# A change to a kernel

A Trainium2 kernel in raw Bass. Each change is traced through the code before it is run; then its result is given, and at the end why.

## The inputs

From the reference program:

~~~python
D_MODEL = 2048
BATCH = 1
SEQ = 256
DEPTH = 1
PLE_DIM = 256
N_HEADS = 16
HEAD_DIM = 128
D_ATTN = N_HEADS * HEAD_DIM
D_RNN = ((4 * D_MODEL // 3 + 255) // 256) * 256
N_RNN_BLOCKS = 16
RNN_BLOCK = D_RNN // N_RNN_BLOCKS
CONV_WIDTH = 4
LRU_C = 8.0
D_FF = ((8 * D_MODEL + 3 * 256 - 1) // (3 * 256)) * 256
Q_BLOCK = 128
EPS = 1e-6
IN_WIDTHS = (D_RNN, D_RNN, D_ATTN, D_ATTN, D_ATTN, D_MODEL, D_MODEL)
D_IN = sum(IN_WIDTHS)
IN_SPLIT_POINTS = tuple(int(v) for v in np.cumsum(IN_WIDTHS)[:-1])
DEPTH_2 = 2
D_MIX = D_MODEL
A_HEADS = 4
A_HEAD_DIM = 128
A_QK_HALF = A_HEAD_DIM // 2
D_A = A_HEADS * A_HEAD_DIM
B_HEADS = 8
B_HEAD_DIM = 128
D_B = B_HEADS * B_HEAD_DIM
DILATED_PATTERNS = ((128, 1), (512, 4), (2048, 16))
D_C = D_MIX - D_A - D_B
CONV_WIDTH_2 = 31
BLOCK = 128
N_BUCKETS = 32
MAX_DISTANCE = 2048
N_ATTN_HEADS = A_HEADS + B_HEADS
ALPHA = (2 * DEPTH_2) ** 0.25
BETA = (8 * DEPTH_2) ** -0.25
EPS_2 = 1e-5
D_IN_2 = sum(IN_SIZES)
def setup_inputs(seed=0):
    out = dict(first_inputs(seed))
    for name, value in second_inputs(seed + 1).items():
        if name != "x":
            out[name + "_2"] = value
    return out
def setup_inputs(seed=0):
    import zlib
    import numpy as np
    out = dict(_drawn_inputs(seed))
    spreads = {}
    factors = {'g_mix': 5.259,
     'b_rg_a': 8.0,
     'b_rg_x': 8.0,
     'q_gain': 8.0,
     'k_gain': 8.0,
     'g_ffn': 4.262,
     'g_ple': 27.907,
     'diff_lambda_2': 6.755,
     'diff_head_gain_2': 43.367,
     'conv_b_2': 8.0,
     'conv_ln_g_2': 41.856,
     'conv_ln_b_2': 38.124}
    for name, (base, spread) in spreads.items():
        noise = np.random.default_rng([zlib.crc32(name.encode()), seed]).standard_normal(out[name].shape)
        drawn = base * np.exp(spread * noise) if base else spread * noise
        out[name] = __import__('jax').numpy.asarray(drawn.astype(out[name].dtype))
    for name, factor in factors.items():
        out[name] = (out[name] * factor).astype(out[name].dtype)
    return out
~~~

## The kernel

This version passes the check below. Parts that the changes do not touch are left out, as marked.

~~~python
import numpy as np
from contextlib import ExitStack
from collections import namedtuple
import concourse.bass as bass
from concourse import mybir
STOP = None
P = 128
T = 256
NB = T // P
D = 2048
DC = D // P
RNN = 2816
RC = RNN // P
# ... lines 14 to 19 left out
COLS = 256
SLOTS = 4
UK = 4
NBUCK = 32
HEADS2 = 12
CONVC = 4
# ... lines 26 to 51 left out
def shape_constants():
    eye = np.eye(P, dtype=np.float32)
    after = np.tril(np.ones((P, P), np.float32), -1)
    ones = np.ones((P, P), np.float32)
    flip = np.ascontiguousarray(eye[:, ::-1])
    before = np.triu(np.ones((P, P), np.float32), 1)
    keep = np.concatenate([before, ones, before], 1)
# ... lines 59 to 67 left out
class Counts:
    def __init__(self, eng, who, turns, real):
        self.eng, self.who, self.turns, self.real = eng, who, turns, real
        self.n, self.per, self.var, self.first, self.loops = {}, {}, None, 0, 0
# ... lines 72 to 85 left out
    def next(self, key, m=1, mul=1):
        self.add(key, m)
        return self.value(key, mul=mul)
    def loop(self, first, last, body):
# ... lines 90 to 96 left out
        self.per = self.turns.get(name, {})
        self.first = first
        with self.eng.Fori(first, last) as i:
            self.var = i
            body(i)
        self.var = None
        met = {k: v - start.get(k, 0) for k, v in self.n.items()}
        assert not self.real or met == {k: self.per.get(k, 0) for k in met}, (name, met, self.per)
        self.turns[name] = met
# ... lines 106 to 113 stand in the diff
    def units(self):
        return [(k, min(UK, self.K - k)) for k in range(0, self.K, UK)][self.part]
class Phase:
    def __init__(self, name, n, body, fresh=None):
        self.name, self.n, self.body, self.fresh = name, n, body, fresh or {}
def each_unit(K):
    return {0: [min(UK, K - k) // 2 for k in range(0, K, UK)]}
def gate_tiles():
    strips, users = [], [[] for _ in range(RC)]
# ... lines 123 to 131 left out
def program(nc, A, turns, real):
# ... lines 133 to 138 left out
    with ctx:
# ... lines 140 to 144 left out
        XRES = sb("XRES", [P, DC, T])
        XH = sb("XH", [P, DC, 2 * T], fr)
# ... lines 147 to 149 left out
        MIX = sb("MIX", [P, DC, T])
        F = sb("F", [P, RC * T])
        RT = sb("RT", [P, 16 * T])
        G = sb("G", [P, 2, 2, T])
        TT = sb("TT", [P, 2, 2, T])
        MATS = sb("MATS", [P, 4 * P])
        VEC = sb("VEC", [P, VEC_N])
        RINV = sb("RINV", [P, T])
        DER = sb("DER", [P, 128])
        PG = ctx.enter_context(nc.psum_tensor("PG", [P, 4, 512], fp))
        PX = ctx.enter_context(nc.psum_tensor("PX", [P, 4, 512], fp))
        strip_dram = nc.dram_tensor("bias_strip", [HEADS2, 384], fp).ap()
        IDENT, AFTER, ONES, FLIP = (MATS[:, P * i:P * i + P] for i in range(4))
        Fv = F[:, :]
        XC = F[:, :].rearrange("p (c t) -> p c t", t=T)
        RTc = RT[:, :].rearrange("p (c t) -> p c t", t=T)
        Gf = G[:, :, :, :].rearrange("p a b t -> p a (b t)")
        Tf = TT[:, :, :, :].rearrange("p a b t -> p a (b t)")
        def vec(name, i=0, m=1):
            at = VEC_AT[name] + i
            return VEC[:, at:at + m] if isinstance(at, int) else VEC[:, bass.ds(at, m)]
        EPS_AP, EPS2_AP = EPS, EPS2
# ... lines 172 to 179 stand in the diff
        CB = RT[:, 12 * T:16 * T].rearrange("p (c t) -> p c t", t=T)
        D_HBA, D_HBX, D_SP, D_NSP, D_QG, D_HG, D_NLAM, D_RED = 0, 22, 44, 66, 88, 89, 91, 93
        D_SS, D_MS, D_R, D_LN = 118, 120, 122, 124
        def der(at, m=1):
            return DER[:, at:at + m]
        QR = F[:, 0:1024].rearrange("p (a n) -> p a n", a=2)
        SQ2 = F[:, 1024:2048].rearrange("p (a n) -> p a n", a=2)
        V = F[:, 2048:2560].rearrange("p (a n) -> p a n", a=4)
        L = F[:, 2560:3328].rearrange("p (a n) -> p a n", a=2)
        SP = F[:, 3328:4096].rearrange("p (a n) -> p a n", a=2)
        T1 = F[:, 4096:4864].rearrange("p (a n) -> p a n", a=2)
        W = F[:, 4864:5632].rearrange("p (a n) -> p a n", a=2)
        KEEP = RT[:, 1024:1408]
        PT = (MIX[:, 5, :], F[:, 4608:4608 + T])
# ... lines 194 to 196 left out
        SG = F[:, 1024:1536]
        SQa = F[:, 1536:2048]
        HCW = 32 + T
        HC = MIX[:, 0:5, :].rearrange("p c t -> p (c t)")[:, 0:CONVC * HCW].rearrange("p (c t) -> p c t", t=HCW)
        CA = MIX[:, 6:10, :]
# ... lines 202 to 213 left out
        TA, TX, AA, TE = (AL[:, 8192 + 768 * q:8192 + 768 * q + 768].rearrange("p (c t) -> p c t", t=T)
                          for q in range(4))
        MIXf = MIX[:, :, :].rearrange("p c t -> p (c t)")
        OUTV = MIXf.rearrange("p (b d) -> p b d", b=NB)
        AB = RT[:, 0:HEADS2 * T].rearrange("p (h t) -> p h t", t=T)
        def wv(ap):
            return ap.rearrange("(c p) n -> p c n", p=P)
        w_in = wv(A["w_in"][0])
        w_rnn, w_att, w_o = wv(A["w_rnn_out"][0]), wv(A["w_attn_out"][0]), wv(A["w_o"][0])
        w_gu, w_dn = wv(A["w_ffn_gu"][0]), wv(A["w_ffn_down"][0])
        w_pg, w_pp = wv(A["w_ple_gate"][0]), wv(A["w_ple_proj"][0])
# ... lines 225 to 242 stand in the diff
        phases.append(Phase("g_r_last", 1, seq(w_in, DC, RNN + 10 * COLS, XH, 1)))
        phases.append(Phase("rnn_out", 4, seq(w_rnn, RC, 0, YH), each_unit(RC)))
        phases.append(Phase("tables", 0, []))
        phases.append(Phase("w_o", 4, seq(w_o, DC, 0, XH), each_unit(DC)))
        at = 0
        for h, K in enumerate(FF_PARTS):
            gu = []
            for m in range(2):
                gu.append(Group(w_gu, DC, P * at + COLS * m, 2 * COLS, YH))
                gu.append(Group(w_gu, DC, FF + P * at + COLS * m, 2 * COLS, YH))
            phases.append(Phase(f"gu{h}", K // 4, gu, each_unit(DC) if h == 0 else None))
            width = 2 if h == 0 else 4
# ... lines 255 to 280 left out
        if STOP:
            names = [p.name for p in phases]
            phases = phases[:names.index(STOP) + 1]
# ... lines 284 to 290 left out
        pool_units, at = {}, 0
# ... lines 292 to 297 left out
        def split_ahead(split, ahead, ph, i, j):
# ... lines 299 to 301 left out
            if len(grp.units()) == 1:
                following = next_group(ph, i, j)
                if following:
                    split(following, slice(0, 1))
                    ahead[0] = 1
        NAMES = ["raw0", "raw1", "raw2", "raw3",
                 "hi", "lo",
                 "unit",
                 "evac",
                 "op",
# ... lines 312 to 317 stand in the diff
                 "dve",
                 "scores",
                 "later",
                 "rms",
# ... lines 322 to 343 left out
        x_sems = [s.x_in0, s.x_in1, s.x_in2, s.x_in3]
# ... lines 345 to 348 left out
        def pair(X, i):
            return X[:, 2 * i:2 * i + 2, :] if isinstance(i, int) else X[:, bass.ds(2 * i, 2), :]
        def hi2(X, i, base=0):
            if isinstance(i, int):
                return X[:, base + 2 * i:base + 2 * i + 2, 0:T]
            return X[:, bass.ds(2 * i + base, 2), 0:T]
        def lo2(X, i, base=0):
# ... lines 356 to 362 stand in the diff
                    A[name].rearrange("a (c p) -> (a c) p", p=P)
                at = 0
                while at < rows:
# ... lines 366 to 388 stand in the diff
                        .then_inc(raw_sems[u % SLOTS], 16)
                    c.add("unit")
            for ph in phases:
# ... lines 392 to 404 stand in the diff
        @block.gpsimd
        def _(pool):
            def low_part(u):
                slot = u % SLOTS
                pool.wait_ge(s.hi, u + 1)
                if u:
                    pool.wait_ge(s.lo, u)
# ... lines 412 to 417 stand in the diff
                    pool.wait_ge(s.evac, GATES_FROM)
                if i >= 8:
                    pool.wait_ge(s.bd, last_user[i - 8] + 1)
                nc.gpsimd.memset(BDS[:, i % 8, :, :], 0.0).then_inc(s.wiped, 1)
                pool.wait_ge(s.wiped, i + 1)
                for n, r0, r1 in pieces:
                    at = RB * n - P * j0
                    for m, w in enumerate((A["w_rg_a"], A["w_rg_x"])):
                        pool.dma_start(BDS[r0 - P * i:r1 - P * i, i % 8, m, at:at + RB],
                                       w[0, n, r0 - RB * n:r1 - RB * n, :]).then_inc(strip_sems[i % 8], 16)
            for n in range(RC // 2):
                pool.wait_ge(s.evac, GROUPS_BEFORE_G_R + n + 1)
                par = (GROUPS_BEFORE_G_R + n) % 2
                nc.gpsimd.tensor_tensor(pair(XC, n), pair(XC, n), G[:, par, :, :], ALU.mult).then_inc(s.gh, 1)
                pool.wait_ge(s.gh, n + 1)
            pool.wait_ge(s.tpd, TPD_STRIP)
            pool.dma_start(strip_dram, MIXf[0:HEADS2, 3500:3884]).then_inc(s.strip, 16)
            pool.wait_ge(s.strip, 16)
            for h in range(HEADS2):
                rows = strip_dram[h, :]
# ... lines 438 to 442 left out
            for l in range(2 if not STOP else 0):
                pool.wait_ge(s.glu, l + 1)
                for tap in range(TAPS2 - POOL_TAPS, TAPS2):
                    for h in range(2):
                        opening = tap == TAPS2 - POOL_TAPS
                        for ch in (2 * h, 2 * h + 1):
                            to = CB[:, ch, :] if opening else PT[ch % 2]
                            ins = nc.gpsimd.tensor_scalar(to, HC[:, ch, tap + 2:tap + 2 + T],
# ... lines 451 to 453 left out
                        ins.then_inc(s.taps, 1)
                        pool.wait_ge(s.taps, n)
                        if not opening:
                            for ch in (2 * h, 2 * h + 1):
                                ins = nc.gpsimd.tensor_tensor(CB[:, ch, :], CB[:, ch, :], PT[ch % 2], ALU.add)
                            n += 1
                            ins.then_inc(s.taps, 1)
# ... lines 461 to 469 left out
        def _(act):
            c = Counts(act, "act", turns, real)
            def done(ins):
                ins.then_inc(s.achain, 1)
                act.wait_ge(s.achain, c.next("achain"))
            def split(grp, some=slice(None)):
                for k, nk in grp.units()[some]:
                    u = c.n.get("unit", 0)
                    act.wait_ge(raw_sems[u % SLOTS], c.value("unit", SLOTS, div=SLOTS, mul=16))
                    if u >= SLOTS:
                        act.wait_ge(s.unit, c.value("unit", 1 - SLOTS))
# ... lines 481 to 483 left out
            def evacuated():
                act.wait_ge(s.evac, c.next("evac"))
            def from_dve():
                act.wait_ge(s.dve, c.next("dve"))
# ... lines 488 to 512 left out
            def a_w():
                from_dve()
                nc.scalar.activation(W, T1, ACT.Exp).then_inc(s.act, 1)
# ... lines 516 to 542 left out
            def post_gate_a(i, j, at):
                if at == 0 and j == 0:
                    a_soft()
                if at == 0 and j == 1:
                    a_w()
                if at == 0 and j == 2:
                    a_o(7)
# ... lines 550 to 555 stand in the diff
                    .then_inc(s.act, 1)
                act.wait_ge(s.act, c.next("act"))
            def lru_step(j):
                chunks = list(range(3 * j, min(3 * j + 3, RC)))
                if j:
                    from_dve()
# ... lines 562 to 591 left out
            def post_rnn_out(i, j):
                evacuated()
                from_dve()
                nc.scalar.activation(hi2(XH, 2 * i + j), pair(MIX, 2 * i + j), ACT.Copy).then_inc(s.act, 1)
                act.wait_ge(s.act, c.next("act"))
            def post_fold(n):
                evacuated()
                from_dve()
                nc.scalar.activation(two(SQP), pair(XRES, n), ACT.Square).then_inc(s.act, 1)
                act.wait_ge(s.act, c.next("act"))
                split_pair(YH, n)
            def two(ap):
                return ap.rearrange("p (c t) -> p c t", t=T)
            def preload_ln():
                nc.scalar.activation(der(D_LN), ONES[:, 0:1], ACT.Ln)
            def inverse_rms(ms, r, ss, width, eps):
                done(nc.scalar.activation(r, ss, ACT.Ln, scale=1.0 / width, bias=eps))
                if ms is not None:
                    nc.scalar.activation(ms, ss, ACT.Identity, scale=1.0 / width, bias=eps)
                nc.scalar.activation(r, r, ACT.Exp, scale=-0.5).then_inc(s.act, 1)
                act.wait_ge(s.act, c.next("act"))
            def first_high(h):
                for q in (2 * h, 2 * h + 1):
                    act.wait_ge(s.tp, q + 1)
                    if q == 0:
                        from_dve()
                    for e in range(2):
                        last = nc.scalar.activation(XH[:, 2 * q + e, 0:T], PX[:, q % 4, T * e:T * e + T], ACT.Copy,
# ... lines 620 to 625 stand in the diff
                for b in range(NB):
                    at = D * b + D // 2 * h
                    last = nc.scalar.activation(MIXf[:, at:at + D // 2], Fv[:, at:at + D // 2], ACT.Square,
                                                accum_out=der((D_SS, D_R)[h] + b))
                return last
            def first_inverse(last):
                done(last)
                for b in range(NB):
# ... lines 634 to 637 left out
                nc.scalar.activation(der(D_R, NB), der(D_R, NB), ACT.Exp, scale=-0.5).then_inc(s.act, 1)
# ... lines 639 to 643 left out
            def tables():
                act.wait_ge(s.op, OPS_MIX)
                act.dma_start(MIXf[0:NBUCK, 3072:3072 + HEADS2], A["rel_bias_2"]).then_inc(s.tab, 16)
                act.dma_start(MIXf[0:NBUCK, 3100:3484], A["c_onehot"]).then_inc(s.tab, 16)
                act.dma_start(MIXf[0:HEADS2, 3500:3884], A["c_add"]).then_inc(s.tab, 16)
                act.dma_start(RT[:, 3072:3584].rearrange("p (b d) -> p b d", b=NB),
                              A["p"][0, 0].rearrange("(b p) d -> p b d", p=P)).then_inc(s.p_in, 16)
            def p_high():
                act.wait_ge(s.tp, TP_P)
                nc.scalar.activation(hi2(YH, 0, base=DC), two(PX[:, 1, :]), ACT.Copy).then_inc(s.act, 1)
# ... lines 654 to 666 left out
            def post_ple(i, j):
# ... lines 668 to 674 left out
                nc.scalar.activation(hi2(XH, 2 * i + j), pair(XRES, 2 * i + j), ACT.Copy).then_inc(s.act, 1)
# ... lines 676 to 707 left out
            def diff_high(m):
                from_dve()
                nc.scalar.activation(hi2(YH, m), two(OA), ACT.Copy).then_inc(s.act, 1)
                act.wait_ge(s.act, c.next("act"))
            def dil_out(i):
                from_dve()
                nc.scalar.activation(hi2(YH, i, base=4), two(OA), ACT.Copy).then_inc(s.act, 1)
# ... lines 715 to 776 left out
            def post_out(n):
                evacuated()
                from_dve()
                if isinstance(n, int) and n == 2:
                    nc.scalar.activation(SQ6, XRES[:, 0:6, :], ACT.Square).then_inc(s.act, 1)
                    act.wait_ge(s.act, c.next("act"))
                elif isinstance(n, int) and n == DC // 2 - 1:
                    nc.scalar.activation(two(SQP), pair(XRES, n), ACT.Square).then_inc(s.sq, 1)
                    act.wait_ge(s.sq, c.next("sq"))
                else:
                    nc.scalar.activation(two(SQP), pair(XRES, n), ACT.Square).then_inc(s.act, 1)
                    act.wait_ge(s.act, c.next("act"))
            def ln(l):
# ... lines 790 to 792 left out
                for q in range(8):
                    from_dve()
                    for e in range(2):
                        ch = 2 * q + e
                        last = nc.scalar.activation(XRES[:, ch, :], TT[:, q % 2, e, :], ACT.Identity,
                                                    bias=vec("ln_b_2", 16 * l + ch))
                    if l == 0:
                        done(last)
                        nc.scalar.activation(hi2(XH, q), pair(XRES, q), ACT.Copy).then_inc(s.act, 1)
                        act.wait_ge(s.act, c.next("act"))
                    else:
# ... lines 804 to 818 stand in the diff
                for l in range(2):
                    nc.scalar.activation(der(D_HG + l), vec("diff_head_gain_2", l), ACT.Copy, scale=1.0 - LAM_INIT[l])
                done(nc.scalar.activation(der(D_SP, RC), vec("lru_lambda", 0, RC), ACT.Abs))
                done(nc.scalar.activation(der(D_SP, RC), der(D_SP, RC), ACT.Exp, scale=-1.0))
                nc.scalar.activation(der(D_SP, RC), der(D_SP, RC), ACT.Ln, bias=1.0).then_inc(s.act, 1)
                act.wait_ge(s.act, c.next("act"))
                from_dve()
                nc.scalar.activation(der(D_RED, 4), der(D_RED, 4), ACT.Exp).then_inc(s.act, 1)
                act.wait_ge(s.act, c.next("act"))
            def post(name):
                return {
# ... lines 830 to 836 stand in the diff
                    "gu0": lambda i, j: post_gu(i, j, 0), "gu1": lambda i, j: post_gu(i, j, 1),
                    "gu2": lambda i, j: post_gu(i, j, 2),
                    "down0": post_plain, "down1": post_plain, "down2": lambda i, j: post_fold(4 * i + j), "ple": post_ple, "conf": post_conf, "dil": post_dil, "diffa": post_diffa, "diffb": post_diffb,
                    "outa": post_outa, "outb": lambda i, j: post_out(2 * i + (j + 2)),
                }.get(name) or post(name[:-1])
            between = {"tables": tables, "ln0": lambda: ln(0), "ln1": lambda: ln(1)}
            pending, later, ahead = [], [derive], [0]
            for ph in phases:
                if ph.name in between:
                    pending.append(between[ph.name])
                    continue
                fn, J = post(ph.name), len(ph.body)
                for j, grp in enumerate(ph.body):
                    if later:
# ... lines 851 to 858 stand in the diff
                    else:
                        split_ahead(split, ahead, ph, 0, j)
                    for job in pending:
                        job()
                    if ph.name == "conf1" and j == 0:
                        split(grp, slice(UK - 1, UK))
# ... lines 865 to 875 left out
        def _(dve):
# ... lines 877 to 879 left out
            def done(ins):
                ins.then_inc(s.chain, 1)
                dve.wait_ge(s.chain, c.next("chain"))
            def split(grp, some=slice(None)):
                for n in range(len(grp.units()))[some]:
# ... lines 885 to 889 left out
                    if by_pool:
                        by_pool.clear()
                        dve.wait_ge(s.lo, c.value("unit"))
                    u = c.n.get("unit", 0)
                    dve.wait_ge(s.hi, c.value("unit", 1))
                    V_.tensor_tensor(WL[:, u % SLOTS, 0:nk, :], RAW[:, u % SLOTS, 0:nk, :],
                                     WH[:, u % SLOTS, 0:nk, :].bitcast(fp), ALU.subtract).then_inc(s.lo, 1)
                    c.add("unit")
            def from_act(m=1):
                dve.wait_ge(s.act, c.next("act", m))
            def evacuate(grp, dst=None):
                par = c.n.get("group", 0) % 2
# ... lines 902 to 908 stand in the diff
                c.add("group")
                dve.wait_ge(s.evac, c.value("group"))
                return Gf[:, par, :]
            def two(ap):
                return ap.rearrange("p (c t) -> p c t", t=T)
            def low(X, i, src, base=0):
                from_act()
                V_.tensor_tensor(lo2(X, i, base), src, hi2(X, i, base).bitcast(fp), ALU.subtract).then_inc(s.op, 1)
                dve.wait_ge(s.op, c.next("op"))
# ... lines 918 to 936 left out
            def a_soft():
# ... lines 938 to 942 left out
                V_.tensor_tensor(SP, SP, KEEP.unsqueeze(1).broadcast_to([P, 2, 384]), ALU.mult).then_inc(s.ready, 1)
                dve.wait_ge(s.ready, c.next("ready"))
            def a_w():
# ... lines 946 to 949 left out
                V_.tensor_tensor(W, W, KEEP.unsqueeze(1).broadcast_to([P, 2, 384]), ALU.mult).then_inc(s.ready, 1)
# ... lines 951 to 972 left out
            def post_gate_a(grp, i, j, at):
# ... lines 974 to 982 left out
                    a_o(7)
                else:
                    evacuate(grp)
# ... lines 986 to 993 stand in the diff
                src = [x[:, e * T:e * T + T] for e in range(2)]
                dst = [XC[:, ch, :] if isinstance(ch, int) else XC[:, bass.ds(ch, 1), :].squeeze(1) for ch in rows]
                for k in range(TAPS - 1, -1, -1):
                    d = TAPS - 1 - k
                    for e in range(2):
                        w = vec("conv_w", k * RC + rows[e])
                        if d == 0:
                            ins = V_.tensor_scalar(dst[e], src[e], w, vec("conv_b", rows[e]), ALU.mult, ALU.add)
                        else:
                            ins = V_.scalar_tensor_tensor(dst[e][:, d:T], src[e][:, 0:T - d], w, dst[e][:, d:T],
# ... lines 1004 to 1006 left out
                ins.then_inc(s.xc, 1)
                dve.wait_ge(s.xc, c.next("xc"))
            def lru_step(j):
                first, m = 3 * j, min(3, RC - 3 * j)
                dve.wait_ge(s.bd, first + m)
                for ch in range(max(0, first - 3), first):
                    if last_user[ch] >= first:
                        ins = V_.tensor_copy(XC[:, ch, :], TE[:, ch % 3, :])
                if j:
                    ins.then_inc(s.dve, 1)
# ... lines 1017 to 1025 left out
                for q in range(m):
                    ch = first + q
                    to = XC[:, ch, :] if last_user[ch] < first + m else TE[:, q, :]
                    ins = V_.tensor_tensor_scan(to, AA[:, q, :], TX[:, q, :], 0.0, ALU.mult, ALU.add)
# ... lines 1030 to 1054 left out
            def accumulate(n, src):
                if isinstance(n, int) and n == 0:
                    done(V_.tensor_copy(two(ACC), src))
                elif isinstance(n, int) and n == DC // 2 - 1:
                    V_.tensor_tensor(two(ACC), two(ACC), src, ALU.add).then_inc(s.ready, 1)
# ... lines 1060 to 1088 left out
            def first_low(h):
# ... lines 1090 to 1093 left out
                for q in (2 * h, 2 * h + 1):
                    from_act()
                    for e in range(2):
                        ch = 2 * q + e
                        ins = V_.scalar_tensor_tensor(XH[:, ch, T:2 * T], PX[:, q % 4, T * e:T * e + T],
                                                      vec("g_mix", ch), XH[:, ch, 0:T].bitcast(fp),
# ... lines 1100 to 1108 stand in the diff
                ins.then_inc(s.ready, 1)
                dve.wait_ge(s.ready, c.next("ready"))
            def first_rows():
                dve.wait_ge(s.ss, c.next("ss"))
                done(V_.tensor_copy(RINV[:, :], PX[:, 0, 0:T]))
            def bias_strip():
                dve.wait_ge(s.tab, 48)
                dve.wait_ge(s.tp, TP_STRIP)
                V_.tensor_tensor(MIXf[0:HEADS2, 3500:3884], PX[0:HEADS2, 2, 0:384], MIXf[0:HEADS2, 3500:3884],
                                 ALU.add).then_inc(s.tpd, 1)
                dve.wait_ge(s.tpd, c.next("tpd"))
# ... lines 1120 to 1143 left out
            def post_ple(grp, i, j):
# ... lines 1145 to 1152 left out
                V_.scalar_tensor_tensor(m, TT[:, 1, :, :], 0.5, m, ALU.mult, ALU.add).then_inc(s.dve, 1)
                dve.wait_ge(s.dve, c.next("dve"))
                low(XH, n, m)
            def post_conf(grp, i, j, l):
# ... lines 1157 to 1161 left out
                elif j in (1, 3):
# ... lines 1163 to 1166 left out
                    V_.tensor_tensor(x, x, TT[:, 1, :, :], ALU.mult).then_inc(s.glu if j == 3 else s.chain, 1)
# ... lines 1168 to 1173 left out
            def taps(k, m, l):
                for t in range(m):
                    tap = k + t
                    for ch in range(CONVC):
                        row = (l * TAPS2) * CONVC + ch
                        at = tap * CONVC + row
                        off = tap + 2
                        src = HC[:, ch, off:off + T] if isinstance(tap, int) else \
                            HC[:, ch, bass.ds(off, T)]
                        if isinstance(tap, int) and tap == 0:
                            ins = V_.tensor_scalar(CA[:, ch, :], src, vec("conv_dw_2", at),
                                                   vec("conv_b_2", CONVC * l + ch), ALU.mult, ALU.add)
                        else:
                            ins = V_.scalar_tensor_tensor(CA[:, ch, :], src, vec("conv_dw_2", at), CA[:, ch, :],
# ... lines 1188 to 1211 left out
            def gate(grp, tell=False):
                x = evacuate(grp)
                from_act()
                ins = V_.scalar_tensor_tensor(SG, Tf[:, 0, :], 1.0, x, ALU.add, ALU.mult)
                if tell:
                    ins.then_inc(s.dve, 1)
# ... lines 1218 to 1232 left out
            def diff_softmax(m, l):
# ... lines 1234 to 1236 left out
                for h in range(2):
                    done(V_.tensor_scalar(der(D_RED + 16 + 4 * h + 2, 2), der(D_RED + 16 + 4 * h + 2, 2),
                                          der(D_NLAM + l), None, ALU.mult))
                    for b, (lo, up) in enumerate(((0, P), (P, 3 * P))):
                        x = S4[:, 2 * h, lo:up]
                        done(V_.tensor_scalar(x, x, der(D_RED + 16 + 4 * h + b), None, ALU.mult))
                        ins = V_.scalar_tensor_tensor(x, S4[:, 2 * h + 1, lo:up],
                                                      der(D_RED + 16 + 4 * h + 2 + b), x, ALU.mult, ALU.add)
                ins.then_inc(s.ready, 1)
                dve.wait_ge(s.ready, c.next("ready"))
            def post_dil(grp, i, j, l):
# ... lines 1248 to 1254 left out
                elif j == 2:
# ... lines 1256 to 1259 left out
                    for h in range(2):
                        for b, (lo, up) in enumerate(((0, P), (P, 3 * P))):
                            x = S4[:, h, lo:up]
                            ins = V_.tensor_scalar(x, x, der(D_RED + 16 + 2 * h + b), None, ALU.mult)
                    ins.then_inc(s.ready, 1)
# ... lines 1265 to 1272 left out
            def post_diffa(grp, i, j, l):
# ... lines 1274 to 1282 left out
                elif j == 1:
                    evacuate(grp, two(QR[:, 1, :]))
                    inverse_root(PN[:, 0:T], PN[:, T:2 * T], NW, sums_read)
                    for ch in range(CONVC):
                        ins = V_.scalar_tensor_tensor(CA[:, ch, :], CA[:, ch, :], vec("conv_ln_g_2", CONVC * l + ch),
                                                      PN[:, T:2 * T], ALU.mult, ALU.mult)
                    done(ins)
                    for ch in range(CONVC):
                        ins = V_.tensor_scalar(CA[:, ch, :], CA[:, ch, :], vec("conv_ln_b_2", CONVC * l + ch), None,
# ... lines 1292 to 1367 left out
            def ln(l):
# ... lines 1369 to 1372 left out
                V_.scalar_tensor_tensor(v, PX[:, 1, 0:T], 1.0 / D, tmp, ALU.mult, ALU.subtract).then_inc(s.dve, 1)
# ... lines 1374 to 1382 left out
                for q in range(DC // 2):
# ... lines 1384 to 1387 left out
                    for e in range(2):
                        ins = V_.scalar_tensor_tensor(TT[:, q % 2, e, :], XRES[:, 2 * q + e, :],
                                                      vec("ln_g_2", DC * l + 2 * q + e), r, ALU.mult, ALU.mult)
                    ins.then_inc(s.dve, 1)
# ... lines 1392 to 1396 left out
            def derive():
                dve.wait_ge(s.tp, DC // 2 + 1)
                V_.tensor_copy(VEC[:, 0:512], PX[:, 2, :])
                V_.tensor_copy(VEC[:, 512:VEC_N], PX[:, 3, 0:VEC_N - 512]).then_inc(s.tpd, 1)
                dve.wait_ge(s.tpd, c.next("tpd"))
# ... lines 1402 to 1442 left out
            pending, later, ahead = [], [derive], [0]
# ... lines 1444 to 1472 left out
            for q in range(DC // 2):
                dve.wait_ge(s.tp, TP_OUT + q + 1)
                V_.tensor_copy(OUTV[:, :, COLS * q:COLS * q + COLS], PG[:, q % 4, :].rearrange(
                    "p (b n) -> p b n", b=NB)).then_inc(s.tpd, 1)
                dve.wait_ge(s.tpd, c.next("tpd"))
        @block.tensor
        def _(pe):
            c = Counts(pe, "pe", turns, real)
            mm = nc.tensor.matmul
            def group(grp, fresh=(), mid=None):
                par = (c.n.get("group", 0) + grp.ahead) % 2
                if grp.opens and c.n.get("group", 0) >= 2:
                    pe.wait_ge(s.evac, c.value("group", grp.ahead - 1))
                units = grp.units()
                for n, (k0, nk) in enumerate(units):
                    slot = c.n.get("unit", 0) % SLOTS
                    pe.wait_ge(s.lo, c.value("unit", 1))
# ... lines 1490 to 1499 left out
                    last.then_inc(s.unit, 1)
# ... lines 1501 to 1531 left out
            def heads_out(tell):
                ready()
                for h in range(2):
                    o = T * h
                    mm(PX[:, 3, o:o + T], V[:, 2 * h, :], W[:, h, 0:T], start=True, stop=False)
                    last = mm(PX[:, 3, o + P:o + T], V[:, 2 * h + 1, :], W[:, h, T:T + P], start=False, stop=True)
                last.then_inc(tell, 1)
            def rows_of_inverse():
                ready()
                for b in range(NB):
                    last = mm(PX[:, 0, P * b:P * b + P], ONES, Gf[:, 1, P * b:P * b + P], start=True, stop=True)
# ... lines 1543 to 1549 stand in the diff
                                               RT[0:m, P * t:P * t + P], IDENT[0:m, 0:m])
                last.then_inc(s.tp, 1)
            def after_attn(i, j):
                if isinstance(i, int) and i == 0 and j == 0:
# ... lines 1554 to 1556 left out
                before = not (isinstance(i, int) and i == 0 and m == 0)
# ... lines 1558 to 1695 left out
            after = {"attn": after_attn, "gate_a0": after_gate_a0, "gate_r": after_gate_r, "gu0": after_gu0,
                     "gu1": after_gu1, "ple": after_ple, "dil0": after_dil, "dil1": after_dil,
                     "diffa0": after_diffa, "diffa1": after_diffa, "diffb0": after_diffb, "diffb1": after_diffb,
                     "outa0": after_outa, "outa1": after_outa, "outb0": after_outb, "outb1": after_outb}
            between = {"tables": lambda: None, "ln0": ln, "ln1": ln}
# ... lines 1701 to 1707 stand in the diff
                        src = D * b + P * (2 * q + e)
                        last = nc.tensor.transpose(PX[:, q % 4, at:at + P], Fv[:, src:src + P], IDENT)
                last.then_inc(s.tp, 1)
            def last_transposes():
# ... lines 1712 to 1734 left out
            for q in range(DC // 2):
                if not STOP:
                    pe.wait_ge(s.final, q + 1)
                if q >= 4:
                    pe.wait_ge(s.tpd, TPD_OUT + q - 3)
# ... lines 1740 to 1749 left out
def kernel(**inputs):
# ... lines 1751 to 1755 left out
    for real in (False, True):
        nc = _bacc.Bacc("TRN2", target_bir_lowering=False, num_devices=1)
        arrays, A = {}, {}
        for name, a in data.items():
            arrays[f"in_{name}_dram"] = a
            A[name] = nc.dram_tensor(f"in_{name}_dram", a.shape, mybir.dt.from_np(a.dtype), kind="ExternalInput").ap()
        A["out"] = nc.dram_tensor("out_0_dram", (1, T, D), mybir.dt.float32, kind="ExternalOutput").ap()
# ... lines 1763 to 1765 left out
~~~

## The check

Each version is built for the chip and then run in the instruction-level simulator with its race detector on. The run must end, and the outputs must be finite and agree with the reference within bounds. A version can fail by a data race, a semaphore race, a deadlock, NaN or inf, wrong values, a read of memory that it has not written, or a refusal by the build. The simulator fills memory that was never written with NaN and refuses most reads of bytes that still belong to an earlier tile.

## Change 1, to the kernel above

~~~diff
--- before.py
+++ after.py
@@ -106,8 +106,10 @@
         for k, v in met.items():
             self.n[k] = start.get(k, 0) + v * (last - first)
 class Group:
-    def __init__(self, W, K, col, step, X, base=0, part=None, opens=True, closes=True, ahead=0, seen=None, pool=()):
+    def __init__(self, W, K, col, step, X, base=0, part=None, opens=True, closes=True, ahead=0, seen=None, pool=(),
+                 rows=False):
         self.W, self.K, self.col, self.step, self.X, self.base = W, K, col, step, X, base
+        self.rows = rows
         self.part, self.opens, self.closes, self.ahead = part or slice(None), opens, closes, ahead
         self.seen = seen or len(self.units())
         self.pool = pool
@@ -172,8 +174,8 @@
         VEC_DMAS = sum(1 + (at % P + rows - 1) // P for at, rows in
                        ((VEC_AT[n], r) for n, r in VEC_ROWS[1:]))
         TP_STRIP, TP_P, TP_OUT = DC // 2 + 3, DC // 2 + 2, DC // 2 + 3
-        TPD_STRIP = TPD_OUT = DC // 2 + 2
-        OPS_MIX = DC // 2 + DC // 2 + RC // 2 + DC // 2
+        TPD_STRIP = TPD_OUT = 2
+        OPS_MIX = DC // 2 + DC // 2 + DC // 2 + RC // 2 + DC // 2
         GATES_FROM = 8 * 3 + 8 + 8
         GROUPS_BEFORE_G_R = GATES_FROM + 11 + 8
         POOL_TAPS = 15
@@ -225,18 +227,18 @@
         QO = 2 * RNN
         KO, VO = QO + D, QO + 2 * D
         GR, GA = QO + 3 * D, QO + 4 * D
-        def seq(w, K, col, X, width=2, base=0):
-            return [Group(w, K, col + COLS * j, COLS * width, X, base) for j in range(width)]
+        def seq(w, K, col, X, width=2, base=0, rows=False):
+            return [Group(w, K, col + COLS * j, COLS * width, X, base, rows=rows) for j in range(width)]
         phases = []
         body = []
         for m in range(2):
             for off in (QO, KO, VO):
-                body.append(Group(w_in, DC, off + COLS * m, 2 * COLS, XH))
+                body.append(Group(w_in, DC, off + COLS * m, 2 * COLS, XH, rows=True))
         phases.append(Phase("attn", 4, body, each_unit(DC)))
-        phases.append(Phase("gate_a0", 1, seq(w_in, DC, GA, XH, 4)))
-        phases.append(Phase("gate_a1", 2, seq(w_in, DC, GA + 4 * COLS, XH)))
+        phases.append(Phase("gate_a0", 1, seq(w_in, DC, GA, XH, 4, rows=True)))
+        phases.append(Phase("gate_a1", 2, seq(w_in, DC, GA + 4 * COLS, XH, rows=True)))
         phases.append(Phase("attn_out", 4, seq(w_att, DC, 0, YH), each_unit(DC)))
-        phases.append(Phase("x_r", 5, seq(w_in, DC, 0, XH)))
+        phases.append(Phase("x_r", 5, seq(w_in, DC, 0, XH), each_unit(DC)))
         phases.append(Phase("x_r_last", 1, seq(w_in, DC, 10 * COLS, XH, 1)))
         phases.append(Phase("gate_r", 1, seq(w_in, DC, GR, XH, 8)))
         phases.append(Phase("g_r", 5, seq(w_in, DC, RNN, XH)))
@@ -312,6 +314,7 @@
                  "x_in0", "x_in1", "x_in2", "x_in3", "mats", "g_in", "vecs", "lam", "keep", "p_in", "tab", "strip", "tb", "out",
                  "tp",
                  "tpd",
+                 "xr_v", "xr_a",
                  "sq",
                  "ss",
                  "act",
@@ -356,7 +359,7 @@
             if isinstance(i, int):
                 return X[:, base + 2 * i:base + 2 * i + 2, T:2 * T]
             return X[:, bass.ds(2 * i + base, 2), T:2 * T]
-        def load_vectors(sp):
+        def load_vectors(pool):
             row = VEC_ROWS[0][1]
             for name, rows in VEC_ROWS[1:]:
                 src = A[name].rearrange("a k (c p) -> (a k c) p", p=P) if len(A[name].shape) == 3 else \
@@ -366,23 +369,27 @@
                     r = (row + at) % P
                     m = min(rows - at, P - r)
                     t = (row + at) // P
-                    sp.dma_start(RT[r:r + m, P * t:P * t + P], src[at:at + m, :]).then_inc(s.vecs, 16)
+                    pool.dma_start(RT[r:r + m, P * t:P * t + P], src[at:at + m, :]).then_inc(s.vecs, 16)
                     at += m
                 row += rows
-            sp.dma_start(KEEP, A["c_keep"]).then_inc(s.keep, 16)
-            sp.dma_start(Fv[:, NB * D:NB * D + 512],
+            pool.dma_start(KEEP, A["c_keep"]).then_inc(s.keep, 16)
+            pool.dma_start(Fv[:, NB * D:NB * D + 512],
                          A["diff_lambda_2"].rearrange("l a d -> (l a d)").partition_broadcast(P)).then_inc(s.lam, 16)
         @block.sync
         def _(sp):
             c = Counts(sp, "sp", turns, real)
             sp.dma_start(RT[0:DC, 0:P], A["g_mix"].rearrange("a (c p) -> (a c) p", p=P)).then_inc(s.g_in, 16)
+            def load_x(h):
+                part = slice(D // 4 * h, D // 4 * (h + 1))
+                sp.dma_start(F[:, 0:NB * D].rearrange("p (b d) -> p b d", b=NB)[:, :, part],
+                             A["x"][0].rearrange("(b p) d -> p b d", p=P)[:, :, part]).then_inc(x_sems[h], 16)
             def load(grp, i):
                 col = grp.col + grp.step * i if grp.step else grp.col
                 cols = slice(col, col + COLS) if isinstance(col, int) else bass.ds(col, COLS)
                 for k, nk in grp.units():
                     u = c.n.get("unit", 0)
-                    if c.n.get("unit", 0) == 1:
-                        sp.wait_ge(s.x_in2, 16)
+                    if c.n.get("unit", 0) < DC // UK:
+                        load_x(u)
                     if u >= SLOTS:
                         sp.wait_ge(s.lo, c.value("unit", 1 - SLOTS))
                     sp.dma_start(RAW[:, u % SLOTS, 0:nk, :], grp.W[:, k:k + nk, cols])\
@@ -392,13 +399,11 @@
                 def turn(i):
                     for grp in ph.body:
                         load(grp, i)
-                        if c.n["unit"] == SLOTS:
-                            load_vectors(sp)
                 if ph.n:
                     turn(0)
                     c.loop(1, ph.n, turn)
             for g in range(DC // 2):
-                sp.wait_ge(s.tpd, 8 + 1 + 1 + g + 1)
+                sp.wait_ge(s.tpd, TPD_OUT + g + 1)
                 sp.dma_start(A["out"][0].rearrange("(b p) d -> p b d", p=P)[:, :, COLS * g:COLS * g + COLS],
                              OUTV[:, :, COLS * g:COLS * g + COLS]).then_inc(s.out, 16)
             sp.wait_ge(s.out, 16 * (DC // 2))
@@ -412,6 +417,7 @@
                 nc.gpsimd.tensor_tensor(WL[:, slot, :, :], RAW[:, slot, :, :], WH[:, slot, :, :].bitcast(fp),
                                         ALU.subtract).then_inc(s.lo, 1)
                 pool.wait_ge(s.lo, u + 1)
+            load_vectors(pool)
             n = 0
             for i, (j0, pieces) in enumerate(strips):
                 if i == 0:
@@ -550,6 +556,11 @@
                 tanh_half(pair(MIX, at + 2 * i + j))
             def post_plain(i, j):
                 evacuated()
+            def post_attn_out(i, j):
+                evacuated()
+                from_dve()
+                nc.scalar.activation(hi2(XH, 2 * i + j), TT[:, j, :, :], ACT.Copy).then_inc(s.act, 1)
+                act.wait_ge(s.act, c.next("act"))
             def split_pair(X, i, src=None, base=0):
                 from_dve()
                 nc.scalar.activation(hi2(X, i, base), TT[:, 0, :, :] if src is None else src, ACT.Copy)\
@@ -620,6 +631,9 @@
                                                     scale=vec("g_mix", 2 * q + e))
                     last.then_inc(s.act, 1)
                     act.wait_ge(s.act, c.next("act"))
+                    if q % 2:
+                        nc.scalar.activation(pair(XRES, q), two(PX[:, q % 4, :]), ACT.Copy).then_inc(s.xr_a, 1)
+                        act.wait_ge(s.xr_a, q // 2 + 1)
             def first_squares(h):
                 for n in (2 * h, 2 * h + 1):
                     act.wait_ge(x_sems[n], 16)
@@ -804,15 +818,11 @@
                         last.then_inc(s.final, 1)
                         act.wait_ge(s.final, c.next("final"))
             act.dma_start(MATS[:, :], A["c_mats"]).then_inc(s.mats, 16)
-            for h in range(4):
-                part = slice(D // 4 * h, D // 4 * (h + 1))
-                act.dma_start(F[:, 0:NB * D].rearrange("p (b d) -> p b d", b=NB)[:, :, part],
-                              A["x"][0].rearrange("(b p) d -> p b d", p=P)[:, :, part]).then_inc(x_sems[h], 16)
             act.wait_ge(s.mats, 16)
             preload_ln()
             c.add("ss")
             def derive():
-                act.wait_ge(s.tpd, DC // 2 + 1)
+                act.wait_ge(s.tpd, 1)
                 for half, src in ((D_HBA, "b_rg_a"), (D_HBX, "b_rg_x")):
                     nc.scalar.activation(der(half, RC), vec(src, 0, RC), ACT.Copy, scale=0.5)
                 nc.scalar.activation(der(D_QG), vec("q_gain"), ACT.Copy, scale=QSCALE)
@@ -830,7 +840,7 @@
                     "attn": post_attn,
                     "gate_a0": lambda i, j: post_gate_a(i, j, 0),
                     "gate_a1": lambda i, j: post_gate_a(i, j, 4),
-                    "attn_out": post_plain, "x_r": post_plain, "x_r_last": post_plain,
+                    "attn_out": post_attn_out, "x_r": post_plain, "x_r_last": post_plain,
                     "gate_r": post_gate_r, "g_r": post_g_r,
                     "g_r_last": lambda i, j: post_g_r(i, j, 10),
                     "rnn_out": post_rnn_out, "w_o": lambda i, j: post_fold(2 * i + j),
@@ -851,8 +861,8 @@
                         for h in range(DC // UK):
                             split(grp, slice(h, h + 1))
                             first_high(h)
-                            if h < 2:
-                                last = first_squares(h)
+                        for h in range(2):
+                            last = first_squares(h)
                         first_inverse(last)
                     elif ph.name == "conf1" and j == 0:
                         split(grp, slice(0, UK - 1))
@@ -902,7 +912,7 @@
                 dve.wait_ge(s.unit, c.next("seen", grp.seen))
                 out = G[:, par, :, :] if dst is None else dst
                 ins = V_.reduce_sum(out, PG[:, 2 * par:2 * par + 2, :].rearrange("p b (h t) -> p b t h", h=2), AX)
-                if grp.W is w_in:
+                if grp.rows:
                     done(ins)
                     ins = V_.tensor_tensor(out, out, RINV[:, :].unsqueeze(1).broadcast_to([P, 2, T]), ALU.mult)
                 ins.then_inc(s.evac, 1)
@@ -986,8 +996,17 @@
                 from_act()
             def post_attn_out(grp, i, j):
                 x = evacuate(grp)
-                m = pair(MIX, 2 * i + j)
+                n = 2 * i + j
+                m = pair(MIX, n)
                 V_.scalar_tensor_tensor(m, m, 1.0, two(x), ALU.add, ALU.mult)
+                for e in range(2):
+                    ch = 2 * n + e
+                    src = XRES[:, ch, :] if isinstance(ch, int) else XRES[:, bass.ds(ch, 1), :].squeeze(1)
+                    ins = V_.scalar_tensor_tensor(TT[:, j, e, :], src, vec("g_mix", ch), RINV[:, :],
+                                                  ALU.mult, ALU.mult)
+                ins.then_inc(s.dve, 1)
+                dve.wait_ge(s.dve, c.next("dve"))
+                low(XH, n, TT[:, j, :, :])
             def post_x_r(grp, i, j, at=0):
                 x = evacuate(grp)
                 rows = [4 * i + 2 * j + e + at for e in range(2)]
@@ -1100,9 +1119,11 @@
                                                       ALU.mult, ALU.subtract)
                     ins.then_inc(s.op, 1)
                     dve.wait_ge(s.op, c.next("op"))
-                    V_.tensor_copy(pair(XRES, q), two(PX[:, q % 4, :])).then_inc(s.tpd, 1)
-                    dve.wait_ge(s.tpd, c.next("tpd"))
+                    if q % 2 == 0:
+                        V_.tensor_copy(pair(XRES, q), two(PX[:, q % 4, :])).then_inc(s.xr_v, 1)
+                        dve.wait_ge(s.xr_v, q // 2 + 1)
             def first_diagonal():
+                dve.wait_ge(s.xr_a, DC // 4)
                 inverse_root(der(D_MS, NB), der(D_R, NB), der(D_SS, NB))
                 for b in range(NB):
                     ins = V_.tensor_scalar(Gf[:, 1, P * b:P * b + P], IDENT, der(D_R + b), None, ALU.mult)
@@ -1543,7 +1564,8 @@
                 last.then_inc(s.ss, 1)
             def vectors():
                 pe.wait_ge(s.vecs, 16 * VEC_DMAS)
-                pe.wait_ge(s.tpd, DC // 2)
+                pe.wait_ge(s.xr_v, DC // 4)
+                pe.wait_ge(s.xr_a, DC // 4)
                 for t in range(VEC_TILES):
                     m = min(P, VEC_N - P * t)
                     last = nc.tensor.transpose(PX[:, 2 + t // 4, P * (t % 4):P * (t % 4) + m],
@@ -1701,7 +1723,8 @@
             def first_transposes(q):
                 pe.wait_ge(x_sems[q // 2], 16)
                 if q >= 4:
-                    pe.wait_ge(s.tpd, q - 3)
+                    pe.wait_ge(s.op, q - 3)
+                    pe.wait_ge((s.xr_v, s.xr_a)[q % 2], (q - 4) // 2 + 1)
                 for e in range(2):
                     for b in range(NB):
                         at = T * e + P * b
~~~

### Trace

1. The hunks in order.
   - `Group` and `seq` gain `rows`. It is set on attn, gate_a0 and gate_a1.
   - `TPD_STRIP = TPD_OUT` goes from 10 to 2. `OPS_MIX` grows by 8.
   - `x_r` gets `each_unit(DC)`.
   - Semaphores `xr_v` and `xr_a` are new.
   - `load_vectors` moves from SP to the Pool queue (RT, KEEP, F 4096:4608).
   - The x loads move from ACT to SP, one before each of units 0 to 3, and the `x_in2` wait goes.
   - The SP output wait uses `TPD_OUT`.
   - ACT gets `post_attn_out` (XH high). ACT also copies odd q from PX to XRES, and `first_squares` moves behind all of `first_high`.
   - ACT `derive` waits for `tpd` 1.
   - DVE `evacuate` multiplies by RINV only for `rows`. DVE `post_attn_out` writes TT and XH low.
   - DVE copies only even q to XRES, and `first_diagonal` waits for `xr_a` 4.
   - PE `vectors` and `first_transposes` get new waits.

2. Arithmetic. XH holds `g_mix * x` for attn and gate_a, and those groups still multiply by RINV. During attn_out, chunk ch of XH becomes `XRES * g_mix * RINV`, and x_r, gate_r and g_r read it without a later multiply. Is any w_in group missed? x_r, x_r_last, gate_r, g_r and g_r_last all follow attn_out, and all have rows=False. Attn's three groups per m have rows=True, and so do both gate_a phases. RINV holds one value per token along the free dimension, the same on every partition, so scaling before or after the contraction is equal. The factor is applied once everywhere.

3. Coverage in attn_out. n = 2i+j with i 0..3 and j 0..1 gives 0..7, and ch = 2n+e gives 0..15. `vec("g_mix", ch)` takes the `bass.ds` branch for a loop value, and XRES uses the same `bass.ds(ch, 1)` then squeeze form as `XC`. Each DVE instruction reads SBUF only, with one [P,1] scalar and two [P,256] tensors, so the operands are legal.

4. Is XRES written before this read? Even pairs are DVE copies followed by `wait_ge(s.xr_v, q // 2 + 1)`. Odd pairs come from ACT, and DVE waits for `xr_a` at DC//4 = 4 in `first_diagonal`, long before attn_out. The xr_a values at q=1,3,5,7 are 1,2,3,4, each with one increment. That closes the new XRES reader.

5. Does rewriting XH race with PE reading it? The last reader is gate_a1. DVE's evacuate for an attn_out group waits for that group's `s.unit`, and matmuls complete in program order, so every gate_a1 matmul has ended. ACT writes XH only after `evacuated()` and `from_dve()`. DVE's `low` waits for ACT through `from_act()` and then increments `op`.

6. TT reuse: `TT[:, j]` at turn i+1 would overwrite what ACT read at turn i. `low(XH, n, ...)` at turn i already waited for ACT's completion, and DVE's own read ended with its `op` wait. Closed.

7. Does PE wait for the new XH? `each_unit(16)` gives [2,2,2,2] for group 0 of x_r, 8 in all, and `low` makes 8 increments. Unit k covers four chunks, that is pairs 2k and 2k+1, produced in order n=0..7. Later groups follow in PE order. The constant `OPS_MIX` was 8+8+11+8 (first low, attn YH, rnn YH, rnn_out XH) and gains 8. The handshake counts of dve and act in attn_out are one increment and one `next` each per group, and both sides run the same loop.

8. tpd: the eight `first_low` increments are gone. `derive` gives 1 and `bias_strip` gives 2, so Pool's strip wait is 2, ACT derive waits for 1, the SP output waits for 2+g+1, and PE waits for TPD_OUT+q-3, which is 3 at q=4. The printed waits agree. Left-out PE lines might hold another tpd constant; none is visible.

9. `first_transposes`, bank q%4. For q=4: `op` >= 1 (DVE finished pair 0) and `xr_v` >= 1 (copy of q=0). For q=5: `op` 2 and `xr_a` 1 (q=1). For q=6: `op` 3 and `xr_v` 2. For q=7: `op` 4 and `xr_a` 2 (q=3). ACT's high read precedes DVE's op through `from_act`. Every reader of the bank is covered. No cycle appears: the copies depend only on tp and on that same engine's progress.

10. `vectors` writes PX banks 2 and 3. The old wait, tpd 8, came after every low. Now xr_v 4 means that DVE finished q=6, and xr_a 4 means that ACT finished q=7. Does anything cover DVE's low of q=7, which reads bank 3? These two waits alone do not. The call's place is in left-out lines. The tp order puts it after the eight transposes, and `after_attn` branches on i == 0 and j == 0. If it runs after attn's first group, that group's last fresh unit has waited for `op` 8, which is pair 7's low. This probably closes it, on an unseen call.

11. `rows_of_inverse` writes PX bank 0 after `ready()`, which `first_diagonal` raises after DVE's lows and after xr_a 4. Bank 0's last readers are both DVE (q=4) and ACT's high, so it is ordered.

12. Loads. `load_x(u)` runs for u=0..3, columns 512u to 512u+511, which are the transposes q=2u and 2u+1 that wait for `x_sems[q // 2]`. All four units lie in the first static group. The removed `x_in2` wait only delayed RAW unit 1 and the loads behind it on SP, and RAW does not overlap F. Could Pool's `load_vectors` collide with g_mix in RT? It starts at row `VEC_ROWS[0][1]`, below the 16 g_mix rows. KEEP is 1024:1408, and lam is F 4096:4608, past x. The readers of the vectors and of lam wait for `vecs` and `lam`. These are plain copies, which the Pool queue may issue.

13. The squares now run later and read Fv. Could DVE overwrite F (`QR` at 0:1024) first? DVE's `first_diagonal` takes the inverse from ACT through `inverse_root`, which follows the squares, and the RINV multiply of the first evacuated group needs it. `last` is still defined by h=1. MIX is scratch until the gates.

14. Same-bank reads. ACT, for odd q, raises `s.act` after its high and then reads `PX[:, q % 4, :]` again for XRES. DVE, released by that same `s.act`, reads the same bank in `first_low`. Nothing orders the two. For q=1 both read bank 1, all 128 partitions. The Trainium skill's PSUM page states that ScalarE and VectorE reads on one bank and quadrant at once raise PSUM_COLLISION on hardware, reads against reads included. Does this fail here? Both accesses are reads, so no order changes a value, and a detector of conflicting accesses needs a write. The check runs in the simulator, and whether it models read-read collisions is not stated. This remains the open hazard.

15. Weighing. Counts, values, and the write-read orders that are printed all close. The riskiest new access is the odd-q PX read by ACT beside DVE's. The PE overwrite of that bank is closed by `pe.wait_ge((s.xr_v, s.xr_a)[q % 2], (q - 4) // 2 + 1)` together with the `s.op` wait; the read-read overlap itself is not closed. Second is the weaker wait in `vectors`, which rests on its place after group 0. A pass is the likelier result, with a data-race report as the main alternative.

Verdict before the run: it passes the check (chance of passing: 64 in 100).

### Result

The version failed with a data race.

~~~text
PsumBankConflict: PSUM bank conflict (core 0): DVE READ(PX) and the earlier Activation READ(PX) both use PSUM bank 5, partitions 0-31, and nothing orders them: the earlier instruction is Activation instruction #8 and engine DVE is only synchronized with Activation instructions through #7.
Prior Instruction I-3220 : ACT Activation wait:S[s_act]>=2 out=[dt.float32@XRES_set+512:[[4096, 128], [1, 512]]] in=[dt.float32@PX_set+512:[[2048, 128], [1, 512]], 0, 1, 0] func=ActivationFunctionType.Copy  update:S[s_xr_a]++1
Current Instruction I-7566 : DVE TensorScalarPtr wait:S[s_act]>=2 out=[dt.float32r@XH_set+1280:[[8192, 128], [1, 256]]] in=[dt.float32@PX_set+512:[[2048, 128], [1, 256]], dt.float32@VEC_set+2:[[564, 128], [1, 1]], dt.float32@XH_set+1024:[[8192, 128], [1, 256]]] op0=AluOpType.mult reverse0=False op1=AluOpType.subtract reverse1=False apply_transpose=False is_tensor_scalar_addr=False is_scalar_tensor_tensor=True is_tensor_tensor_scan=False negate_second_output=False 
~~~

## Trying a fix

Step 14 found this: at q=1 ACT's I-3220 copy into `XRES` and DVE's I-7566 in `first_low` both need only `s_act` 2. The copy must precede that signal. Step 10's weaker `vectors` wait also needs `op` 8.

~~~diff
--- before.py
+++ after.py
@@ -627,4 +627,7 @@
                     if q == 0:
                         from_dve()
+                    if q % 2:
+                        nc.scalar.activation(pair(XRES, q), two(PX[:, q % 4, :]), ACT.Copy).then_inc(s.xr_a, 1)
+                        act.wait_ge(s.xr_a, q // 2 + 1)
                     for e in range(2):
                         last = nc.scalar.activation(XH[:, 2 * q + e, 0:T], PX[:, q % 4, T * e:T * e + T], ACT.Copy,
@@ -632,7 +635,4 @@
                     last.then_inc(s.act, 1)
                     act.wait_ge(s.act, c.next("act"))
-                    if q % 2:
-                        nc.scalar.activation(pair(XRES, q), two(PX[:, q % 4, :]), ACT.Copy).then_inc(s.xr_a, 1)
-                        act.wait_ge(s.xr_a, q // 2 + 1)
             def first_squares(h):
                 for n in (2 * h, 2 * h + 1):
@@ -1565,4 +1565,5 @@
             def vectors():
                 pe.wait_ge(s.vecs, 16 * VEC_DMAS)
+                pe.wait_ge(s.op, DC // 2)
                 pe.wait_ge(s.xr_v, DC // 4)
                 pe.wait_ge(s.xr_a, DC // 4)
~~~

For odd q, both ACT reads of the bank now end before `s.act` releases DVE's low. The copy needs only `tp`, so no new cross-engine cycle arises and every count stays. PE's `vectors` additionally waits for the eighth low, which the old `tpd` 8 wait implied. The remaining risk is another race hidden behind the first, perhaps in the moved loads or squares, or in left-out lines. Chance of passing: 77 in 100.

The patched version passed the check.

The pass confirms that the odd-q race is gone and reports no other; the patched version was not run on a chip. It cures the fault and gives up the overlap of DVE's odd-q low with ACT's copy. "The copy must precede that signal" is too strong: ACT could wait for `s.op` at `q + 1` before copying. "also needs `op` 8" is not shown: no run tested that hunk alone, and the reported race was elsewhere.

## Why change 1 failed

Two engines may not access one PSUM bank and quadrant unordered, two reads included. The rule comes from the message and from the Trainium skill's PSUM page. Before the change, ACT's only read here was the high that raises `s.act`, and DVE made both later reads itself.

A chip would be harmed when the reads overlap: the page measured ScalarE-read with VectorE-read raising `PSUM_COLLISION` and mostly returning wrong data. One increment releases both reads, so overlap is likely (not run).

The trace in hindsight. Step 14 found the exact pair, q=1 included, and said "Nothing orders the two". It then dismissed it with "a detector of conflicting accesses needs a write", an assumption about the checker that nothing supported. The PSUM page cited in that same step says that reads against reads are included. The step's "no order changes a value" also misses that, by the same page, overlapping reads mostly return wrong data. Step 15 called the overlap "not closed" and still forecast a pass. An unordered pair that is present at the first odd q should have decided the forecast.

Step 10's doubt about `vectors` is a separate matter. The patched version adds a wait for `s.op` at `DC // 2` = 8, which covers DVE's low of q=7 in PX bank 3 wherever the call stands.

The counts in steps 4, 7 and 8 hold: `xr_a` 1 to 4, eight more `op` increments, and `TPD_OUT` reduced to 2.

To carry over. When a PSUM read is added, check that it is ordered against every access by another engine to the same bank and quadrant; two unordered reads already conflict. A semaphore increment made before the new read does not order that read before the work that the increment releases.
